# A change to a kernel

A Trainium2 kernel in raw Bass. Each change is traced through the code before it is run; then its result is given, and at the end why.

## The inputs

From the reference program:

~~~python
D_MODEL = 1024
BATCH = 1
SEQ = 256
DEPTH = 1
DEC_BATCH = 8
DEC_SEQ = 1
PAST_LEN = 2048
PAGE_SIZE = 128
POOL_WIDTH = D_MODEL // 2
POOL_GROUPS = 4
POOL_GROUP_DIM = POOL_WIDTH // POOL_GROUPS
POOL_WINDOWS = (2, 4, 8, 16)
POOL_HIST = max(POOL_WINDOWS) - 1
MLSTM_WIDTH = D_MODEL - POOL_WIDTH
MLSTM_HEADS = 4
HEAD_DIM = MLSTM_WIDTH // MLSTM_HEADS
CHUNK = 128
MIX_WIDTH = POOL_WIDTH + MLSTM_WIDTH
IN_COLS = POOL_WIDTH + 4 * MLSTM_WIDTH + 2 * MLSTM_HEADS
N_EXPERTS = 32
TOP_K = 4
D_FF = D_MODEL
SWIGLU_ALPHA = 1.702
SWIGLU_LIMIT = 7.0
MOE_BLOCK = 128
PLE_DIM = 256
DN_ALPHA = (2 * DEPTH) ** 0.25
DN_BETA = (8 * DEPTH) ** -0.25
LN_EPS = 1e-5
F32 = jnp.float32
kernel_name = 'hybrid_pool_mlstm_moe_deepnorm_step'
_drawn_inputs = setup_inputs
def setup_inputs(seed: int = 0) -> dict:
    key = jax.random.key(seed)
    ks = jax.random.split(key, 27)
    def nrm(k, shape, s):
        return s * jax.random.normal(k, shape, F32)
    H, dh = MLSTM_HEADS, HEAD_DIM
    return {
        'x_prompt': nrm(ks[0], (BATCH, SEQ, D_MODEL), 1.0),
        'x_sample': nrm(ks[1], (DEC_BATCH, DEC_SEQ, D_MODEL), 1.0),
        'state_pool': nrm(ks[2], (DEPTH, DEC_BATCH, POOL_HIST, POOL_WIDTH), 1.0),
        'state_mlstm_C': nrm(ks[3], (DEPTH, DEC_BATCH, H, dh, dh), 0.1),
        'state_mlstm_n': nrm(ks[4], (DEPTH, DEC_BATCH, H, dh), 0.1),
        'state_mlstm_m': nrm(ks[5], (DEPTH, DEC_BATCH, H), 0.5),
        'p_prompt': nrm(ks[6], (DEPTH, BATCH, SEQ, PLE_DIM), 1.0),
        'p_sample': nrm(ks[7], (DEPTH, DEC_BATCH, DEC_SEQ, PLE_DIM), 1.0),
        'w_in': nrm(ks[8], (DEPTH, D_MODEL, IN_COLS), D_MODEL ** -0.5),
        'b_i': nrm(ks[9], (DEPTH, H), 0.1),
        'b_f': jax.random.uniform(ks[10], (DEPTH, H), F32, 3.0, 6.0),
        'w_pool': nrm(ks[11], (DEPTH, POOL_GROUPS, POOL_GROUP_DIM, POOL_GROUP_DIM), POOL_GROUP_DIM ** -0.5),
        'pool_scale': 1.0 + nrm(ks[12], (DEPTH, POOL_WIDTH), 0.1),
        'mh_g': 1.0 + nrm(ks[13], (DEPTH, MLSTM_WIDTH), 0.1),
        'w_out': nrm(ks[14], (DEPTH, MIX_WIDTH, D_MODEL), DN_BETA * MIX_WIDTH ** -0.5),
        'ln1_g': 1.0 + nrm(ks[15], (DEPTH, D_MODEL), 0.1),
        'ln1_b': nrm(ks[16], (DEPTH, D_MODEL), 0.02),
        'w_router': nrm(ks[17], (DEPTH, D_MODEL, N_EXPERTS), D_MODEL ** -0.5),
        'b_router': nrm(ks[18], (DEPTH, N_EXPERTS), 0.01),
        'w_mlp1': nrm(ks[19], (DEPTH, N_EXPERTS, D_MODEL, 2 * D_FF), D_MODEL ** -0.5),
        'b_mlp1': nrm(ks[20], (DEPTH, N_EXPERTS, 2 * D_FF), 0.02),
        'w_mlp2': nrm(ks[21], (DEPTH, N_EXPERTS, D_FF, D_MODEL), DN_BETA * D_FF ** -0.5),
        'b_mlp2': nrm(ks[22], (DEPTH, N_EXPERTS, D_MODEL), 0.02),
        'ln2_g': 1.0 + nrm(ks[23], (DEPTH, D_MODEL), 0.1),
        'ln2_b': nrm(ks[24], (DEPTH, D_MODEL), 0.02),
        'w_ple': nrm(ks[25], (DEPTH, PLE_DIM, D_MODEL), DN_BETA * PLE_DIM ** -0.5),
        'w_ple_gate': nrm(ks[26], (DEPTH, D_MODEL, D_MODEL), D_MODEL ** -0.5),
    }
def setup_inputs(seed=0):
    import zlib
    import numpy as np
    out = dict(_drawn_inputs(seed))
    spreads = {}
    factors = {'b_router': 3.347, 'b_mlp1': 8.0, 'b_mlp2': 6.29, 'ln2_b': 2.974}
    for name, (base, spread) in spreads.items():
        noise = np.random.default_rng([zlib.crc32(name.encode()), seed]).standard_normal(out[name].shape)
        drawn = base * np.exp(spread * noise) if base else spread * noise
        out[name] = __import__('jax').numpy.asarray(drawn.astype(out[name].dtype))
    for name, factor in factors.items():
        out[name] = (out[name] * factor).astype(out[name].dtype)
    return out
~~~

## The kernel

This version passes the check below. Parts that the changes do not touch are left out, as marked.

~~~python
from contextlib import ExitStack
import numpy as np
import concourse.bass as bass
from concourse import mybir
F32 = mybir.dt.float32
BF16 = mybir.dt.bfloat16
I32 = mybir.dt.int32
U32 = mybir.dt.uint32
ALU = mybir.AluOpType
ACT = mybir.ActivationFunctionType
AX = mybir.AxisListType
P = 128
D = 1024
KD = D // P
SEQ = 256
SAMPLES = 8
TOK = SEQ + SAMPLES
CHUNKS = [(0, P), (P, P), (SEQ, SAMPLES)]
HEADS = 4
HD = 128
HIST = 15
WINDOWS = (2, 4, 8, 16)
STATES = SAMPLES * HEADS
EXPERTS = 32
TOPK = 4
FF = 1024
PLE = 256
# ... lines 28 to 33 stand in the diff
EPS = 1e-5
LIMIT = 7.0
SIG = 1.702
SLOTS = 16
SLOT = 2048
UNITS = 12
FIRST = 4
# ... lines 41 to 46 stand in the diff
C_HIST = C_EXP + EXPERTS
C_CNT = C_HIST + 4 * SAMPLES
C_RANK = C_CNT + 4 * 16
C_HALF = C_RANK + 3 * TOPK
# ... lines 51 to 56 left out
C_END = C_KIND + 2
# ... lines 58 to 70 left out
    for c, (t0, _) in enumerate(CHUNKS):
# ... lines 72 to 82 left out
def build(nc, consts, x_prompt, x_sample, state_pool, state_C, state_n, state_m, p_prompt, p_sample,
# ... lines 84 to 87 left out
    with ExitStack() as ctx:
        def sb(name, shape, dt=F32):
            return ctx.enter_context(nc.sbuf_tensor(name, shape, dt))
        sems = {}
        def sem(name):
            if name not in sems:
                sems[name] = ctx.enter_context(nc.semaphore(name))
            return sems[name]
        ctx.enter_context(nc.allow_non_contiguous_dma(reason="gate columns and small states"))
        ring = sb("ring", [P, SLOTS, SLOT])
        cst = sb("cst", [P, C_END])
# ... lines 99 to 104 left out
        wpool = sb("wpool", [P, 4, P])
        hist_mix = sb("hist_mix", [P, D])
# ... lines 107 to 110 left out
        srow = sb("srow", [STATES, 7, HD])
        scol = sb("scol", [P, 4, STATES])
        stat = sb("stat", [P, 64])
        bank = [ctx.enter_context(nc.psum_tensor(f"bank{b}", [P, 512], F32)) for b in range(8)]
        ident = cst[:, C_ID:C_ID + P]
        ones = cst[:, C_ONES:C_ONES + P]
        eps = cst[:, C_EPS:C_EPS + 1]
        xtok = xreg[:, :].rearrange("p (c d) -> p c d", c=3)
# ... lines 119 to 129 left out
        ROW_G, ROW_EMT, ROW_WK, ROW_SC = 0, 2, 4, 6
# ... lines 131 to 137 stand in the diff
        nout = small[0:HEADS, 36:37]
# ... lines 139 to 151 left out
        s_col = [stat[0:STATES, 2 + i:3 + i] for i in range(14)]
        (S_M0, S_LF, S_INTER, S_M, S_NM, S_DW, S_SC, S_EMT, S_QK, S_NQ, S_DEN, S_R, S_T, S_RSTD) = range(14)
# ... lines 154 to 162 left out
        scq = sb("scq", [P, STATES])[:, :]
# ... lines 164 to 173 stand in the diff
        qb = slots(12, 2, STATES * HD).rearrange("p (s k) -> p s k", s=STATES)
# ... lines 175 to 178 left out
        def part(n):
            off[0] += n
            return moe[:, off[0] - n:off[0]]
        info = part(6).rearrange("p (c v) -> p c v", c=3)
# ... lines 183 to 192 left out
        val_table = part(6 * TABLE).rearrange("p (c n v) -> p c n v", c=3, v=2)
# ... lines 194 to 211 stand in the diff
        x1T = xT
        q_row = nc.dram_tensor("q_row", (STATES, HD), F32).ap()
        k_row = nc.dram_tensor("k_row", (STATES, HD), F32).ap()
        ff_rows = nc.dram_tensor("ff_rows", (TOK * TOPK * 2, 512), F32).ap()
# ... lines 216 to 226 left out
        def unit_place(slot, u):
# ... lines 228 to 233 stand in the diff
            s = slot_of(body_unit)
            return sum(slot_of(v) == s for v in range(body_unit + 1))
        before = [2 if s < 4 else 1 if s < 10 else 0 for s in range(SLOTS)]
        @block.sync
        def _(sp):
            for c, (t0, n) in enumerate(CHUNKS):
                src = x_prompt[0, t0:t0 + n, :] if c < 2 else x_sample[:, 0, :]
                sp.dma_start(xtok[0:n, c, :], src).then_inc(sem(f"x_in{c}"), 16)
# ... lines 242 to 251 left out
            for g in range(3):
                rows_ = slice(g * EXPERTS, (g + 1) * EXPERTS)
                sp.dma_start(bsrc[rows_, 0:2 * FF], b_mlp1[0]).then_inc(sem("bias_in"), 16)
# ... lines 255 to 261 stand in the diff
# ... lines 262 to 265 left out
# ... lines 266 to 272 stand in the diff
            sp.dma_start(k_row, srow[:, SK, :]).then_inc(sem("qk_row"), 16)
            sp.wait_ge(sem("qk_row"), 32)
            sp.wait_ge(sem("bias_cast"), 3)
            sp.dma_start(kb, k_row.partition_broadcast(P)).then_inc(sem("kb_in"), 16)
# ... lines 277 to 279 left out
            for n in range(UNITS * STEP):
                s = slot_of(n)
                if n < UNITS:
                    if s < 10:
                        sp.wait_ge(sem("tile_ps"), 4 * (s // 2) + 4)
                    if s == 8:
                        sp.wait_ge(sem("mem_ps"), 2)
                        for c in range(2):
                            sp.dma_start(xtok[:, c, :], x_prompt[0, c * P:(c + 1) * P, :]).then_inc(sem("x_again"), 16)
# ... lines 289 to 306 left out
            npass = sp.value_load(extra[0:1, 0:1], min_val=0, max_val=PASSES - 1) + 1
# ... lines 308 to 312 left out
# ... lines 313 to 339 stand in the diff
        def _(pe):
# ... lines 341 to 356 left out
            last.then_inc(sem("gates_ps"), 1)
# ... lines 358 to 411 left out
            pe.matmul(bank[5][0:HEADS, 0:SEQ], ident[0:2 * HEADS, HEADS:2 * HEADS], gates[:, 0:SEQ],
# ... lines 413 to 419 stand in the diff
            pe.wait_ge(sem("rows_ready"), 1)
            for q in range(7):
                pe.transpose(bank[7][:, 4 * q:4 * q + 4], rows[:, q, :], ident[0:HEADS, 0:HEADS])
# ... lines 423 to 429 stand in the diff
# ... lines 430 to 432 left out
                pe.transpose(bank[6][0:STATES, i * HD:(i + 1) * HD], scol[:, i, :], ident).then_inc(sem("srow_ps"), 1)
# ... lines 434 to 445 left out
            for c in range(2):
# ... lines 447 to 453 stand in the diff
# ... lines 454 to 536 left out
            pe.transpose(bank[7][0:STATES, 0:P], scq, ident).then_inc(sem("scq_ps"), 1)
# ... lines 538 to 541 left out
            for h in range(HEADS):
                pe.transpose(bank[4][:, h * P:(h + 1) * P], CT[:, h, :], ident)
# ... lines 544 to 550 stand in the diff
                w = ring[:, k // 2, :].rearrange("p (k n) -> p k n", k=2)
# ... lines 552 to 566 left out
            for a in range(3):
                m = CHUNKS[a][1]
# ... lines 569 to 581 stand in the diff
# ... lines 582 to 587 left out
                for k in range(KD):
# ... lines 589 to 591 left out
# ... lines 592 to 598 stand in the diff
                gather()
                pe.wait_ge(sem("act_ready"), n + 1)
# ... lines 601 to 606 stand in the diff
                    pe.matmul(bank[4][BLOCK * h:BLOCK * (h + 1), :], sel[:, j % 2, :],
                              bias_parts[:, 2 * FF + 512 * h:2 * FF + 512 * h + 512], start=True, stop=False)
                for k in range(8):
# ... lines 610 to 618 left out
                    if k % 2 == 1:
# ... lines 620 to 625 stand in the diff
                for j in range(STEP):
# ... lines 627 to 655 stand in the diff
                    for k in range(4):
                        kk = 4 * half + k
# ... lines 658 to 672 stand in the diff
            counts = {}
            def step(ins, name="dve_chain"):
                counts[name] = counts.get(name, 0) + 1
                ins.then_inc(sem(name), 1)
                dve.wait_ge(sem(name), counts[name])
            TT = dve.tensor_tensor
            TS = dve.tensor_scalar
# ... lines 680 to 702 left out
            step(TT(s_spread.rearrange("g (b h) -> g b h", h=HEADS),
# ... lines 704 to 710 stand in the diff
# ... lines 711 to 731 left out
            step(STT(s_col[S_T], f_, -1.0, f_, ALU.mult, ALU.min), "soft_ready")
# ... lines 733 to 739 stand in the diff
# ... lines 740 to 781 left out
            step(TS(srow[:, SPROD, :], srow[:, SK, :], s_col[S_DW], None, ALU.mult))
# ... lines 783 to 789 stand in the diff
# ... lines 790 to 798 left out
            dve.engine_nop().then_inc(sem("vtok_done"), 1)
# ... lines 800 to 828 left out
            def mix_heads(c):
                dve.wait_ge(sem("hT_ps"), c + 1)
                dve.wait_ge(sem("tile_act"), 12)
                for h in range(HEADS):
                    ins = STT(mixT[:, 4 + h, c * P:(c + 1) * P], bank[6][:, h * P:(h + 1) * P], mhg[:, h:h + 1],
                              proj[:, T_O + h, c * P:(c + 1) * P], ALU.mult, ALU.mult)
                ins.then_inc(sem("hT_done"), 1)
# ... lines 836 to 847 left out
            step(TT(CT, CT, dec_b.unsqueeze(2).to_broadcast([P, HEADS, P]), ALU.mult))
# ... lines 849 to 855 stand in the diff
            step(STT(s_col[S_T], s_col[S_DEN], -1.0, s_col[S_DEN], ALU.mult, ALU.max))
# ... lines 857 to 861 left out
# ... lines 862 to 868 stand in the diff
                          proj[:, T_O + h, SEQ:TOK], ALU.mult, ALU.mult)
            ins.then_inc(sem("shT_done"), 1)
            def layer_norm(i, c, n, name):
                x = xtok[0:n, c, :]
                halves = [slice(0, 512), slice(512, 1024)]
                dve.wait_ge(sem("dve_chain"), counts["dve_chain"])
                step(dve.bn_aggr(ln_mv[0:n, :], ln_bn[0:n, :]), name + "_mv")
                for s in halves:
                    more(STT(x[:, s], x[:, s], ln_mv[0:n, 0:1], lnreg[0:n, s], ALU.subtract, ALU.mult))
                dve.wait_ge(sem(name + "_rstd"), i + 1)
                step(dve.reciprocal(ln_rstd[0:n, :], ln_rstd[0:n, :]))
                for h, s in enumerate(halves):
                    more(STT(x[:, s], x[:, s], ln_rstd[0:n, :], lnreg[0:n, D + 512 * h:D + 512 * h + 512],
                             ALU.mult, ALU.add), name + "_ready")
            def half_stats(n, half, x):
                more(dve.bn_stats(ln_bn[0:n, 6 * half:6 * half + 6], x))
# ... lines 885 to 941 left out
            def one_hot(n, parity):
                TT(onehot, cst[:, C_SLOT:C_SLOT + P].unsqueeze(1).to_broadcast([P, 3, P]),
                   pos_table[:, :, bass.ds(n, 1)].to_broadcast([P, 3, P]), ALU.is_equal).then_inc(sem("onehot_ready"), 1)
                dve.tensor_copy(info, val_table[:, :, bass.ds(n, 1), :].rearrange("p c o v -> p c (o v)"))\
# ... lines 946 to 957 stand in the diff
# ... lines 958 to 960 left out
                for q in range(2):
                    TS(glu[:, q, :], hb[q][:, 0, :], LIMIT, None, ALU.min).then_inc(sem("glu_ready"), 1)
                for q in range(2):
                    TS(lin[:, q, :], hb[q][:, 1, :], LIMIT, -LIMIT, ALU.min, ALU.max).then_inc(sem("lin_ready"), 1)
                dve.wait_ge(sem("lin_ready"), (n + 1) * 2)
                dve.wait_ge(sem("glu_ready"), (n + 1) * 2)
                STT(lin, lin, 1.0, glu, ALU.add, ALU.mult).then_inc(sem("h_read"), 1)
# ... lines 968 to 975 stand in the diff
            step(dve.tensor_reduce(gsum[:, 0:1], bank[4][:, 0:EXPERTS], AX.X, ALU.max))
            step(TS(gate4, cst[:, C_LIM:C_LIM + 4], gsum[:, 0:1], None, ALU.is_lt))
# ... lines 978 to 983 stand in the diff
# ... lines 984 to 986 left out
            for c, (t0, n) in enumerate(CHUNKS):
                dve.wait_ge(sem("pT_ps"), c + 1)
# ... lines 989 to 1015 stand in the diff
# ... lines 1016 to 1021 left out
            for g in (1, 3, 5):
                c = g // 2
                t0, n = CHUNKS[c]
# ... lines 1025 to 1027 left out
            act.wait_ge(sem("gates_ps"), 1)
            act.wait_ge(sem("gate_in"), 48)
            act.activation(gates[:, :], bank[6][0:2 * HEADS, 0:TOK], ACT.Identity, bias=gbias).then_inc(sem("gates_done"), 1)
            act.dma_start(srow[:, SN, :], state_n[0].rearrange("b h k -> (b h) k")).then_inc(sem("states_in"), 16)
            act.dma_start(s_col[S_M0], state_m.rearrange("o b h -> (b h) o")).then_inc(sem("states_in"), 16)
# ... lines 1033 to 1111 left out
            act.copy(urow[:, :], bank[7][0:HIST + SAMPLES, :]).then_inc(sem("cfin_done"), 1)
# ... lines 1113 to 1121 left out
            act.copy(ncol_out[:, :], bank[3][0:HEADS, 0:P]).then_inc(sem("cfin_done"), 1)
            act.copy(Cfin, bank[4][:, :].rearrange("p (h d) -> p h d", h=HEADS)).then_inc(sem("cfin_done"), 1)
            act.wait_ge(sem("s_mv_ready"), 1)
            root(s_col[S_RSTD], s_mv[:, 1:2], "h_rstd")
            def ln_root(i, c, name):
                n = CHUNKS[c][1]
                act.wait_ge(sem(name + "_mv"), i + 1)
# ... lines 1129 to 1136 stand in the diff
                             bank[6 + half][:, :].rearrange("p (k t) -> p k t", k=4)[:, :, 0:n])\
                       .then_inc(sem(name + "_done"), 1)
            def top_exp(i):
                n = CHUNKS[ORDER[i]][1]
                act.wait_ge(sem("top_ready"), i + 1)
                act.activation(gate4[0:n, :], top[0:n, 0:TOPK], ACT.Exp, bias=gsum[0:n, 0:1]).then_inc(sem("top_exp"), 1)
# ... lines 1143 to 1146 left out
                   .then_inc(sem("mix2_done"), 1)
# ... lines 1148 to 1183 stand in the diff
            def step(ins):
                chain[0] += 1
                ins.then_inc(sem("pool_chain"), 1)
                pool.wait_ge(sem("pool_chain"), chain[0])
            step(pool.memset(window[:, :, 0:16], 0.0))
            for g, w in enumerate(WINDOWS):
# ... lines 1190 to 1193 left out
                src, shift = 0, 1
                while shift < w:
                    step(pool.tensor_tensor(window[:, 1 - src, 16:], window[:, src, 16:],
                                            window[:, src, 16 - shift:16 + SEQ - shift], ALU.add))
                    src, shift = 1 - src, 2 * shift
# ... lines 1199 to 1207 left out
                step(pool.tensor_copy(ukeep[:, g, HIST:HIST + SAMPLES], u[:, SEQ:TOK]))
# ... lines 1209 to 1216 stand in the diff
            step(pool.tensor_tensor(Cst, Cst, scol[:, 0, :].unsqueeze(2).to_broadcast([P, STATES, HD]), ALU.mult))
            pool.wait_ge(sem("mem_ps"), 2)
            step(pool.memset(xtok[:, 2, :], 0.0))
            pool.dma_start(xtok[0:SAMPLES, 2, :], x_sample[:, 0, :]).then_inc(sem("x2_again"), 16)
# ... lines 1221 to 1223 left out
            step(pool.tensor_tensor(Cst, Cst, kb, ALU.add))
            pool.engine_nop().then_inc(sem("Cnew_done"), 1)
            pool.dma_start(C_sample[0].rearrange("b h v k -> v (b h) k"), Cst).then_inc(sem("C_out"), 16)
            pool.wait_ge(sem("cfin_done"), 3)
            pool.dma_start(pool_prompt[0, 0], urow[0:HIST, :]).then_inc(sem("small_out"), 16)
            pool.dma_start(pool_sample[0, :, HIST - 1, :], urow[HIST:HIST + SAMPLES, :]).then_inc(sem("small_out"), 16)
            pool.dma_start(C_prompt[0, 0].rearrange("h v k -> v h k"), Cfin).then_inc(sem("small_out"), 16)
            pool.dma_start(n_prompt[0, 0], ncol_out[:, :]).then_inc(sem("small_out"), 16)
# ... lines 1232 to 1239 stand in the diff
            pool.dma_start(lnreg[:, D:2 * D], ln2_b.partition_broadcast(P).rearrange("p o d -> p (o d)"))\
                .then_inc(sem("ln2_in"), 16)
            def expert(n, j):
                pool.wait_ge(sem("out_done"), n + 2)
# ... lines 1244 to 1254 stand in the diff
            npass = pool.value_load(extra[0:1, 0:1], min_val=0, max_val=PASSES - 1) + 1
# ... lines 1256 to 1276 left out
~~~

## The check

Each version is built for the chip and then run in the instruction-level simulator with its race detector on. The run must end, and the outputs must be finite and agree with the reference within bounds. A version can fail by a data race, a semaphore race, a deadlock, NaN or inf, wrong values, a read of memory that it has not written, or a refusal by the build. The simulator fills memory that was never written with NaN and refuses most reads of bytes that still belong to an earlier tile.

## Change 1, to the kernel above

~~~diff
--- before.py
+++ after.py
@@ -28,6 +28,7 @@
 BLOCK = 64
 PASSES = -(-TOK // BLOCK)
 STEP = 4
+BUFFERS = STEP
 TABLE = PASSES * EXPERTS + 2 * STEP
 FAR = 16384.0
 ALPHA = 2.0 ** 0.25
@@ -41,6 +42,7 @@
 COLUMNS_IN = (0, 512, 1024, 1536, 2048)
 T_U, T_Q, T_K, T_V, T_O = range(0, 20, 4)
 TILES = 20
+LAST_ORDER = (2, 0, 1)
 ORDER = (0, 2, 1)
 C_ID, C_CAUSAL, C_BEFORE, C_ONES, C_SLOT = 0, 128, 256, 384, 512
 C_EXP = 640
@@ -131,7 +133,6 @@
         maxdiag = [xreg[0:HEADS, 2048 + 512 * c:2560 + 512 * c].rearrange("p (h t) -> p h t", h=HEADS)
                    for c in range(2)]
         gates = sb("gates", [2 * HEADS, TOK])
-        fgate = sb("fgate", [HEADS, SEQ])
         gcol = small[:, 0:28]
         dec_b = small[:, 28:32]
         nstate = small[:, 32:36]
@@ -164,10 +165,11 @@
         s_spread = small[0:2 * HEADS, 54:86]
         ukeep = sb("ukeep", [P, 4, HIST + SAMPLES])
         urow = sb("urow", [HIST + SAMPLES, 4 * P])
-        SMALL_OUTS = 8
+        SMALL_OUTS = 6
         Cfin = window[:, :, :].rearrange("p a t -> p (a t)")[:, 0:512].rearrange("p (h d) -> p h d", h=HEADS)
         mix2 = hist_mix[0:SAMPLES, :]
         SQ, SK, SV, SN, SCQ, SY, SPROD = range(7)
+        fgate = srow[0:HEADS, SCQ:SCQ + 2, :].rearrange("h i d -> h (i d)")
         def slots(s, n, width):
             return ring[:, s:s + n, :].rearrange("p s f -> p (s f)")[:, 0:width]
         Cst = slots(10, 2, STATES * HD).rearrange("p (s k) -> p s k", s=STATES)
@@ -194,18 +196,19 @@
         mask = part(3 * EXPERTS).rearrange("p (c e) -> p c e", c=3)
         assert off[0] <= T_O * TOK
         onehot = part(3 * P).rearrange("p (c s) -> p c s", c=3)
-        xgT = part(512).rearrange("p (k s) -> p k s", k=KD)
+        xgT = part(512).rearrange("p (q h s) -> p q h s", q=4, h=2)
         glu = part(512).rearrange("p (q f) -> p q f", q=2)
         lin = part(512).rearrange("p (q f) -> p q f", q=2)
         sig = part(512).rearrange("p (q f) -> p q f", q=2)
         act_out = part(512)
         assert off[0] <= TILES * TOK
         mix_flat = mixT[:, :, :].rearrange("p k n -> p (k n)")
-        aT = mix_flat[:, 0:512].rearrange("p (m s) -> p m s", m=4)
-        eout = mix_flat[:, 512:1536].rearrange("p (b d) -> p b d", b=2)
+        eout = mix_flat[:, 0:BUFFERS * 512].rearrange("p (b d) -> p b d", b=BUFFERS)
+        aT = wpool[:, :, :]
+        xg = hist_mix[:, 0:512].rearrange("p (q d) -> p q d", q=4)
         sel = sb("sel", [3 * EXPERTS, 2, BLOCK], BF16)
-        egate = sb("egate", [P, 2])
-        erow = sb("erow", [P, 2], U32)
+        egate = sb("egate", [P, BUFFERS])
+        erow = sb("erow", [P, BUFFERS], U32)
         idx8 = sb("idx8", [P, 8], U32)
         extra = sb("extra", [P, 1], I32)
         wrout = sb("wrout", [P, KD, EXPERTS])
@@ -228,6 +231,8 @@
             if u < 8:
                 return ring[:, slot, :]
             return ring[:, slot, :].rearrange("p (a f) -> p a f", a=2)
+        def ff_sum(c):
+            return slots(10 + 2 * c, 2, 4096).rearrange("p (k d) -> p k d", k=TOPK)
         def slot_of(body_unit):
             return (FIRST + body_unit) % SLOTS
         def landings(body_unit):
@@ -255,7 +260,7 @@
                 sp.dma_start(bsrc[rows_, 2 * FF:3 * FF], b_mlp2[0]).then_inc(sem("bias_in"), 16)
             load_block(3)
             load_block(4)
-            sp.dma_start(Cst, state_C[0].rearrange("b h v k -> v (b h) k")).then_inc(sem("C_in"), 16)
+            sp.dma_start(Cst, state_C[0].rearrange("b h v k -> v (b h) k")).then_inc(sem("cq_in"), 16)
             def load_w_out(s):
                 sp.wait_ge(sem("tile_ps"), 4 * (s // 2) + 4)
                 sp.dma_start(ring[:, s, :].rearrange("p (k n) -> p k n", k=2),
@@ -266,7 +271,7 @@
             sp.wait_ge(sem("srow_ready"), 1)
             sp.dma_start(q_row, srow[:, SQ, :]).then_inc(sem("qk_row"), 16)
             sp.wait_ge(sem("qk_row"), 16)
-            sp.dma_start(qb, q_row.partition_broadcast(P)).then_inc(sem("qb_in"), 16)
+            sp.dma_start(qb, q_row.partition_broadcast(P)).then_inc(sem("cq_in"), 16)
             load_w_out(2)
             load_w_out(3)
             sp.wait_ge(sem("srow_ready"), 2)
@@ -313,27 +318,37 @@
             used = npass * (EXPERTS * UNITS)
             def wait_slot(s):
                 sp.wait_ge(sem("units_used"), used + ((s - FIRST) % SLOTS + 1 - SLOTS))
-            for i in range(4):
+            def load_gate_weights(i):
                 wait_slot(4 + i)
                 sp.dma_start(ring[:, 4 + i, :].rearrange("p (k n) -> p k n", k=2),
                              w_ple_gate[0, 256 * i:256 * i + 256, :].rearrange("(k p) n -> p k n", p=P))\
                   .then_inc(sem("wpg_in"), 16)
+            for i in range(3):
+                load_gate_weights(i)
             wait_slot(9)
             sp.dma_start(ring[:, 8, :].rearrange("p (k n) -> p k n", k=2),
-                         w_ple[0].rearrange("(k p) n -> p k n", p=P)).then_inc(sem("wple_in"), 16)
+                         w_ple[0].rearrange("(k p) n -> p k n", p=P)).then_inc(sem("ple_in"), 16)
             for c, (t0, n) in enumerate(CHUNKS):
                 src = p_prompt[0, 0, t0:t0 + n, :] if c < 2 else p_sample[0, :, 0, :]
-                sp.dma_start(ring[0:n, 9, c * PLE:(c + 1) * PLE], src).then_inc(sem("p_in"), 16)
-            sp.wait_ge(sem("rows_out"), npass * (16 * EXPERTS))
-            for c, (t0, n) in enumerate(CHUNKS):
-                sp.dma_start(slots(10 + 2 * c, 2, 4096)[0:n, :],
-                             ff_rows.rearrange("(t r) f -> t (r f)", r=2 * TOPK)[t0:t0 + n, :])\
-                  .then_inc(sem(f"ff_in{c}"), 16)
-            for c, (t0, n) in enumerate(CHUNKS):
-                sp.wait_ge(sem("y_done"), c + 1)
+                sp.dma_start(ring[0:n, 9, c * PLE:(c + 1) * PLE], src).then_inc(sem("ple_in"), 16)
+            for j in range(BUFFERS):
+                sp.wait_ge(sem(f"rows_out{j}"), npass * (16 * EXPERTS // STEP) + (16 if j >= 2 else 0))
+            for c in LAST_ORDER:
+                t0, n = CHUNKS[c]
+                if c == 1:
+                    load_gate_weights(3)
+                for part_ in range(2):
+                    sp.dma_start(ff_sum(c)[0:n, 2 * part_:2 * part_ + 2, :].rearrange("p k d -> p (k d)"),
+                                 ff_rows.rearrange("(t r) f -> t (r f)", r=2 * TOPK)
+                                 [t0:t0 + n, 2048 * part_:2048 * part_ + 2048]).then_inc(sem(f"ff_in{part_}{c}"), 16)
+            for i, c in enumerate(LAST_ORDER):
+                t0, n = CHUNKS[c]
                 dst = y_prompt[0, t0:t0 + n, :] if c < 2 else y_sample[:, 0, :]
-                sp.dma_start(dst, xtok[0:n, c, :]).then_inc(sem("y_out"), 16)
-            sp.wait_ge(sem("y_out"), 48)
+                for half in range(2):
+                    sp.wait_ge(sem("y_done"), 2 * i + half + 1)
+                    s = slice(512 * half, 512 * half + 512)
+                    sp.dma_start(dst[:, s], xtok[0:n, c, s]).then_inc(sem("y_out"), 16)
+            sp.wait_ge(sem("y_out"), 96)
             sp.wait_ge(sem("C_out"), 16)
             sp.wait_ge(sem("small_out"), 16 * SMALL_OUTS)
         @block.tensor
@@ -413,7 +428,7 @@
                       start=True, stop=True)
             pe.wait_ge(sem("spread_ready"), 1)
             pe.matmul(bank[5][0:STATES, SEQ:SEQ + 2], s_spread, cst[0:2 * HEADS, C_KIND:C_KIND + 2],
-                      start=True, stop=True).then_inc(sem("gsel_ps"), 1)
+                      start=True, stop=True).then_inc(sem("gates_ps"), 1)
             for t in range(1, 6):
                 project(t)
             pe.wait_ge(sem("hist_done"), 1)
@@ -423,7 +438,7 @@
             pe.matmul(bank[7][:, 28:32], ones[0:HEADS, :], ddiag, start=True, stop=True).then_inc(sem("gcol_ps"), 1)
             for c in range(2):
                 pe.matmul(bank[2 + c][:, :], ones[0:HEADS, :], maxdiag[c].rearrange("p h t -> p (h t)"),
-                          start=True, stop=True).then_inc(sem("max_ps"), 1)
+                          start=True, stop=True).then_inc(sem("scores_ps"), 1)
             def sample_rows(i):
                 pe.wait_ge(sem("scol_ready"), i + 1)
                 if i == 0:
@@ -447,7 +462,7 @@
                 for h in range(HEADS):
                     last = pe.matmul(bank[4 + c][:, h * P:(h + 1) * P], proj[:, T_K + h, c * P:(c + 1) * P],
                                      proj[:, T_Q + h, c * P:(c + 1) * P], start=True, stop=True)
-                last.then_inc(sem("score_ps"), 1)
+                last.then_inc(sem("scores_ps"), 1)
             pool_mix(0)
             project(14)
             pe.wait_ge(sem("sdiag_ready"), 1)
@@ -544,7 +559,7 @@
             pe.transpose(bank[3][0:HEADS, 0:P], nstate, ident).then_inc(sem("cfin_ps"), 1)
             pe.wait_ge(sem("sh_ready"), 1)
             pe.transpose(bank[7][:, P:P + STATES], srow[:, SY, :], ident[0:STATES, 0:STATES])\
-              .then_inc(sem("shT_ps"), 1)
+              .then_inc(sem("scq_ps"), 1)
             pe.wait_ge(sem("shT_done"), 1)
             pe.wait_ge(sem("cfin_done"), 3)
             for k in range(KD):
@@ -569,13 +584,17 @@
                 last = pe.matmul(bank[4][:, 0:EXPERTS], ones[0:m, :], mask[0:m, a, :], start=(a == 0), stop=(a == 2))
             last.then_inc(sem("pos_ps"), 1)
             def gather():
-                for c in range(3):
-                    pe.matmul(bank[5][:, 0:2], onehot[:, c, :], info[:, c, :], start=(c == 0), stop=(c == 2))
-                for k in range(KD):
-                    for c in range(3):
-                        last = pe.matmul(bank[2][:, k * BLOCK:(k + 1) * BLOCK], xtok[:, c, k * P:(k + 1) * P],
-                                         onehot[:, c, 0:BLOCK], start=(c == 0), stop=(c == 2))
+                for c, (_, n) in enumerate(CHUNKS):
+                    pe.matmul(bank[5][:, 0:2], onehot[0:n, c, :], info[0:n, c, :], start=(c == 0), stop=(c == 2))
+                for c, (_, n) in enumerate(CHUNKS):
+                    for h in range(2):
+                        last = pe.matmul(bank[2][BLOCK * h:BLOCK * (h + 1), :], onehot[0:n, c, 0:BLOCK],
+                                         xtok[0:n, c, 512 * h:512 * h + 512], start=(c == 0), stop=(c == 2))
                 last.then_inc(sem("gathered"), 1)
+            def turn_gathered():
+                for q in range(4):
+                    last = pe.transpose(bank[6][:, q * P:(q + 1) * P], xg[:, q, :], ident)
+                last.then_inc(sem("xgT_ps"), 1)
             def expert(n, j):
                 i4 = n - j
                 pe.wait_ge(sem("xg_done"), n * 3 + 3)
@@ -592,7 +611,7 @@
                     for q in range(2):
                         for t in range(2):
                             col = FF * t + 512 * q
-                            last = pe.matmul(bank[q][BLOCK * t:BLOCK * (t + 1), :], xgT[:, k, :],
+                            last = pe.matmul(bank[q][BLOCK * t:BLOCK * (t + 1), :], xgT[:, k % 4, k // 4, :],
                                              ring[:, s, col:col + 512], start=False, stop=(k == KD - 1))
                     last.then_inc(sem("units_used"), 1)
                 pe.wait_ge(sem("onehot_ready"), n * 3 + 6)
@@ -601,6 +620,8 @@
                 for m in range(4):
                     last = pe.transpose(bank[3][:, m * P:(m + 1) * P], act_out[:, m * P:(m + 1) * P], ident)
                 last.then_inc(sem("aT_ps"), 1)
+                pe.wait_ge(sem("xg_copied"), n + 2)
+                turn_gathered()
                 pe.wait_ge(sem("aT_done"), n + 1)
                 pe.wait_ge(sem("out_done"), n + 1)
                 for h in range(2):
@@ -620,6 +641,8 @@
                         last.then_inc(sem("units_used"), 1)
             pe.wait_ge(sem("onehot_ready"), 3)
             gather()
+            pe.wait_ge(sem("xg_copied"), 1)
+            turn_gathered()
             pe.wait_ge(sem("passes_ready"), 1)
             npass = pe.value_load(extra[0:1, 0:1], min_val=0, max_val=PASSES - 1) + 1
             with pe.Fori(0, npass * EXPERTS, STEP) as n:
@@ -627,29 +650,31 @@
                     expert(n + j, j)
             pe.wait_ge(sem("out_done"), npass * EXPERTS + 1)
             pe.wait_ge(sem("xg_done"), npass * (3 * EXPERTS) + 3)
-            pe.wait_ge(sem("p_in"), 48)
+            pe.wait_ge(sem("ple_in"), 64)
             for c, (t0, n) in enumerate(CHUNKS):
                 for k in range(2):
                     last = pe.transpose(bank[c][:, k * P:k * P + n],
                                         ring[0:n, 9, c * PLE + k * P:c * PLE + (k + 1) * P], ident[0:n, 0:n])
                 last.then_inc(sem("pT_ps"), 1)
-            pe.wait_ge(sem("wple_in"), 16)
             pT = ring[:, 9, 768:768 + 2 * TOK].rearrange("p (k n) -> p k n", k=2)
             wple_sb = ring[:, 8, :].rearrange("p (k n) -> p k n", k=2)
-            for c, (t0, n) in enumerate(CHUNKS):
-                pe.wait_ge(sem("pT_done"), c + 1)
+            for i, c in enumerate(LAST_ORDER):
+                t0, n = CHUNKS[c]
+                pe.wait_ge(sem("pT_done"), 3)
                 for half in range(2):
-                    g = 2 * c + half
+                    g = 2 * i + half
                     if g >= 2:
                         pe.wait_ge(sem("ple_done"), g - 1)
                     for k in range(2):
                         last = pe.matmul(bank[4 + half][0:n, :], pT[:, k, t0:t0 + n],
                                          wple_sb[:, k, half * 512:half * 512 + 512], start=(k == 0), stop=(k == 1))
                     last.then_inc(sem("ple_ps"), 1)
-            pe.wait_ge(sem("wpg_in"), 64)
-            for c, (t0, n) in enumerate(CHUNKS):
+            def gate_weights(k):
+                return ring[:, 4 + k // 2, :].rearrange("p (k n) -> p k n", k=2)[:, k % 2, :]
+            for i, c in enumerate(LAST_ORDER):
+                t0, n = CHUNKS[c]
                 for half in range(2):
-                    g = 2 * c + half
+                    g = 2 * i + half
                     pe.wait_ge(sem("ln2_ready"), g + 1)
                     if g >= 2:
                         pe.wait_ge(sem("x2T_done"), g - 1)
@@ -658,15 +683,22 @@
                         last = pe.transpose(bank[6 + half][:, k * P:k * P + n],
                                             xtok[0:n, c, kk * P:(kk + 1) * P], ident[0:n, 0:n])
                     last.then_inc(sem("x2T_ps"), 1)
-                pe.wait_ge(sem("x2T_done"), 2 * c + 2)
+                pe.wait_ge(sem("x2T_done"), 2 * i + 2)
+                pe.wait_ge(sem("wpg_in"), 64)
+                if c == 2:
+                    for k in range(KD):
+                        for q in range(4):
+                            last = pe.matmul(bank[3][32 * q:32 * q + n, 0:256], x1T[:, k, t0:t0 + n],
+                                             gate_weights(k)[:, 256 * q:256 * q + 256],
+                                             start=(k == 0), stop=(k == KD - 1))
+                    last.then_inc(sem("gate_ps"), 2)
+                    continue
+                pe.wait_ge(sem("ple_done"), 6)
                 for half in range(2):
-                    g = 2 * c + half
-                    if g >= 4:
-                        pe.wait_ge(sem("sig_done"), g - 3)
                     for k in range(KD):
-                        w = ring[:, 4 + k // 2, :].rearrange("p (k n) -> p k n", k=2)
-                        last = pe.matmul(bank[g % 4][0:n, :], x1T[:, k, t0:t0 + n],
-                                         w[:, k % 2, half * 512:half * 512 + 512], start=(k == 0), stop=(k == KD - 1))
+                        last = pe.matmul(bank[(0, 1, 2, 4)[2 * c + half]][0:n, :], x1T[:, k, t0:t0 + n],
+                                         gate_weights(k)[:, half * 512:half * 512 + 512],
+                                         start=(k == 0), stop=(k == KD - 1))
                     last.then_inc(sem("gate_ps"), 1)
         @block.vector
         def _(dve):
@@ -704,7 +736,7 @@
                     gates[:, SEQ:TOK].unsqueeze(2).to_broadcast([2 * HEADS, SAMPLES, HEADS]),
                     cst[0:2 * HEADS, C_HEAD:C_HEAD + STATES].rearrange("g (b h) -> g b h", h=HEADS), ALU.mult),
                  "spread_ready")
-            dve.wait_ge(sem("gsel_ps"), 1)
+            dve.wait_ge(sem("gates_ps"), 2)
             step(dve.tensor_copy(fgate[:, :], bank[5][0:HEADS, 0:SEQ]))
             step(STT(softp, fgate[:, :], -1.0, fgate[:, :], ALU.mult, ALU.min), "soft_ready")
             empty_tile(2)
@@ -733,7 +765,7 @@
             dve.wait_ge(sem("gcol_ps"), 1)
             step(dve.tensor_copy(small[:, 0:32], bank[7][:, 0:32]), "gcol_done")
             for c in range(2):
-                dve.wait_ge(sem("max_ps"), c + 1)
+                dve.wait_ge(sem("scores_ps"), c + 1)
                 for h in range(HEADS):
                     g0 = 4 * (ROW_G + c) + h
                     more(TS(decayed[:, c, h, :], bank[2 + c][:, h * P:(h + 1) * P], gcol[:, g0:g0 + 1], 0.0,
@@ -783,7 +815,7 @@
             step(STT(srow[:, SN, :], srow[:, SN, :], s_col[S_SC], srow[:, SPROD, :], ALU.mult, ALU.add), "sn_ready")
             step(TS(sdiag, ident[0:STATES, 0:STATES], s_col[S_SC], None, ALU.mult), "sdiag_ready")
             for c in range(2):
-                dve.wait_ge(sem("score_ps"), c + 1)
+                dve.wait_ge(sem("scores_ps"), c + 3)
                 more(TT(decayed[:, c], decayed[:, c], bank[4 + c][:, :].rearrange("p (h t) -> p h t", h=HEADS),
                         ALU.mult), "decayed_ready")
             empty_tile(14)
@@ -849,7 +881,6 @@
             step(TT(CT, CT, bank[4][:, :].rearrange("p (h d) -> p h d", h=HEADS), ALU.add))
             step(TT(nstate, nstate, dec_b, ALU.mult))
             step(TT(nstate, nstate, bank[3][:, 16:20], ALU.add), "ct_ready")
-            mix_heads(1)
             dve.wait_ge(sem("scq_ps"), 1)
             step(TS(srow[:, SCQ, :], bank[7][0:STATES, 0:P], s_col[S_SC], None, ALU.mult))
             step(STT(srow[:, SY, :], srow[:, SV, :], s_col[S_QK], srow[:, SCQ, :], ALU.mult, ALU.add))
@@ -862,7 +893,8 @@
             dve.wait_ge(sem("h_rstd"), 3)
             step(dve.reciprocal(s_col[S_RSTD], s_col[S_RSTD]))
             step(TS(srow[:, SY, :], srow[:, SY, :], s_mv[:, 0:1], s_col[S_RSTD], ALU.subtract, ALU.mult), "sh_ready")
-            dve.wait_ge(sem("shT_ps"), 1)
+            mix_heads(1)
+            dve.wait_ge(sem("scq_ps"), 2)
             for h in range(HEADS):
                 ins = STT(mixT[:, 4 + h, SEQ:TOK],
                           bank[7][:, P:P + STATES].rearrange("p (b h) -> p h b", h=HEADS)[:, h, :], mhg[:, h:h + 1],
@@ -946,12 +978,14 @@
                    .then_inc(sem("onehot_ready"), 1)
                 dve.tensor_copy(sel[:, parity, :], cst[0:3 * EXPERTS, bass.ds(n + C_SEL, 1)]
                                 .to_broadcast([3 * EXPERTS, BLOCK])).then_inc(sem("onehot_ready"), 1)
-            def gathered(n, parity):
+            def gathered(n, buffer):
                 dve.wait_ge(sem("gathered"), n + 1)
-                TS(erow[:, parity:parity + 1], bank[5][:, 0:1], 2.0, cst[:, C_HALF:C_HALF + 1], ALU.mult, ALU.add)\
+                TS(erow[:, buffer:buffer + 1], bank[5][:, 0:1], 2.0, cst[:, C_HALF:C_HALF + 1], ALU.mult, ALU.add)\
                     .then_inc(sem("xg_done"), 1)
-                dve.tensor_copy(egate[:, parity:parity + 1], bank[5][:, 1:2]).then_inc(sem("xg_done"), 1)
-                dve.tensor_copy(xgT, bank[2][:, :].rearrange("p (k s) -> p k s", k=KD)).then_inc(sem("xg_done"), 1)
+                dve.tensor_copy(egate[:, buffer:buffer + 1], bank[5][:, 1:2]).then_inc(sem("xg_done"), 1)
+            def turned(n):
+                dve.wait_ge(sem("xgT_ps"), n + 1)
+                dve.tensor_copy(xgT, bank[6][:, :].rearrange("p (q h s) -> p q h s", q=4, h=2)).then_inc(sem("xg_done"), 1)
             def expert(n, j):
                 dve.wait_ge(sem("gathered"), n + 1)
                 dve.wait_ge(sem("out_done"), n + 1)
@@ -968,8 +1002,9 @@
                 dve.wait_ge(sem("h_read"), n + 2)
                 dve.wait_ge(sem("sig_ready"), n + 1)
                 TT(act_out.rearrange("p (q f) -> p q f", q=2), lin, sig, ALU.mult).then_inc(sem("act_ready"), 1)
-                dve.wait_ge(sem("rows_left"), n + 1)
-                gathered(n + 1, (j + 1) % 2)
+                dve.wait_ge(sem("rows_left"), n + 2)
+                gathered(n + 1, (j + 1) % BUFFERS)
+                turned(n + 1)
             dve.wait_ge(sem("dve_chain"), counts["dve_chain"])
             dve.engine_nop().then_inc(sem("h_read"), 1)
             one_hot(0, 0)
@@ -978,6 +1013,7 @@
             step(dve.tensor_reduce(gsum[:, 1:2], gate4, AX.X, ALU.add))
             step(dve.tensor_copy(extra[:, :], gsum[:, 1:2]), "passes_ready")
             gathered(0, 0)
+            turned(0)
             dve.wait_ge(sem("passes_ready"), 1)
             npass = dve.value_load(extra[0:1, 0:1], min_val=0, max_val=PASSES - 1) + 1
             with dve.Fori(0, npass * EXPERTS, STEP) as n:
@@ -989,27 +1025,29 @@
                 dve.tensor_copy(pT[:, :, t0:t0 + n], bank[c][:, 0:2 * P].rearrange("p (k t) -> p k t", k=2)[:, :, 0:n])\
                    .then_inc(sem("pT_done"), 1)
             dve.wait_ge(sem("ln2_in"), 32)
-            for c, (t0, n) in enumerate(CHUNKS):
-                f = slots(10 + 2 * c, 2, 4096)[0:n, :].rearrange("p (k d) -> p k d", k=TOPK)
-                dve.wait_ge(sem(f"ff_in{c}"), 16)
-                step(TT(f[:, 0:2, :], f[:, 0:2, :], f[:, 2:4, :], ALU.add))
+            for i, c in enumerate(LAST_ORDER):
+                n = CHUNKS[c][1]
+                f = ff_sum(c)[0:n]
+                dve.wait_ge(sem(f"ff_in0{c}"), 16)
                 step(STT(xtok[0:n, c, :], xtok[0:n, c, :], ALPHA, f[:, 0, :], ALU.mult, ALU.add))
                 step(TT(xtok[0:n, c, :], xtok[0:n, c, :], f[:, 1, :], ALU.add))
+                dve.wait_ge(sem(f"ff_in1{c}"), 16)
+                step(TT(xtok[0:n, c, :], xtok[0:n, c, :], f[:, 2, :], ALU.add))
                 for half in range(2):
-                    half_stats(n, half, xtok[0:n, c, 512 * half:512 * half + 512])
-                layer_norm(c, c, n, "ln2")
+                    x = xtok[0:n, c, 512 * half:512 * half + 512]
+                    step(TT(x, x, f[:, 3, 512 * half:512 * half + 512], ALU.add))
+                    half_stats(n, half, x)
+                layer_norm(i, c, n, "ln2")
+            for i, c in enumerate(LAST_ORDER):
+                n = CHUNKS[c][1]
                 for half in range(2):
-                    dve.wait_ge(sem("x2T_ps"), 2 * c + half + 1)
-                    dve.tensor_copy(x1T[:, 4 * half:4 * half + 4, t0:t0 + n],
-                                    bank[6 + half][:, :].rearrange("p (k t) -> p k t", k=4)[:, :, 0:n])\
-                       .then_inc(sem("x2T_done"), 1)
-            for c, (t0, n) in enumerate(CHUNKS):
-                f = slots(10 + 2 * c, 2, 4096)[0:n, :].rearrange("p (k d) -> p k d", k=TOPK)
-                dve.wait_ge(sem("sig_done"), 2 * c + 2)
-                dve.wait_ge(sem("ple_done"), 2 * c + 2)
-                ple = ring[0:n, c, 0:D]
-                step(TT(f[:, 0, :], f[:, 0, :], ple, ALU.mult))
-                step(TT(xtok[0:n, c, :], xtok[0:n, c, :], f[:, 0, :], ALU.add), "y_done")
+                    s = slice(512 * half, 512 * half + 512)
+                    gate = ff_sum(c)[0:n, 0, s]
+                    dve.wait_ge(sem("sig_done"), 4 if c == 2 else 2 * i + half + 3)
+                    dve.wait_ge(sem("ple_done"), 2 * i + 2)
+                    dve.wait_ge(sem("x2T_ps"), 2 * i + 2)
+                    step(TT(gate, gate, ring[0:n, c, s], ALU.mult))
+                    step(TT(xtok[0:n, c, s], xtok[0:n, c, s], gate, ALU.add), "y_done")
         @block.scalar
         def _(act):
             act.dma_start(cst[:, :], consts).then_inc(sem("cst_in"), 16)
@@ -1129,8 +1167,8 @@
                 if i:
                     act.wait_ge(sem(name + "_ready"), 2 * i)
                 root(ln_rstd[0:n, :], ln_mv[0:n, 1:2], name + "_rstd")
-            def turned(i, name):
-                t0, n = CHUNKS[ORDER[i]]
+            def turned(i, c, name):
+                t0, n = CHUNKS[c]
                 for half in range(2):
                     act.wait_ge(sem(name + "_ps"), 2 * i + half + 1)
                     act.copy(x1T[:, 4 * half:4 * half + 4, t0:t0 + n],
@@ -1148,36 +1186,49 @@
             ln_root(1, 2, "ln1")
             ln_root(2, 1, "ln1")
             for i in range(3):
-                turned(i, "x1T")
+                turned(i, ORDER[i], "x1T")
                 top_exp(i)
             def expert(n, j):
                 act.wait_ge(sem("glu_ready"), n * 2 + 2)
                 act.activation(sig, glu, ACT.Sigmoid, scale=SIG).then_inc(sem("sig_ready"), 1)
+                act.wait_ge(sem("gathered"), n + 2)
+                act.copy(hist_mix[:, 0:512], bank[2][:, :]).then_inc(sem("xg_copied"), 1)
                 act.wait_ge(sem("aT_ps"), n + 1)
                 act.copy(aT, bank[3][:, :].rearrange("p (m s) -> p m s", m=4)).then_inc(sem("aT_done"), 1)
                 act.wait_ge(sem("units_used"), n * UNITS + UNITS)
                 act.wait_ge(sem("rows_left"), n + 1)
-                act.activation(eout[:, j % 2, :], bank[4][:, :], ACT.Copy, scale=egate[:, j % 2:j % 2 + 1])\
+                act.activation(eout[:, j, :], bank[4][:, :], ACT.Copy, scale=egate[:, j:j + 1])\
                    .then_inc(sem("out_done"), 1)
+            act.wait_ge(sem("gathered"), 1)
+            act.copy(hist_mix[:, 0:512], bank[2][:, :]).then_inc(sem("xg_copied"), 1)
             act.nop().then_inc(sem("out_done"), 1)
             act.wait_ge(sem("passes_ready"), 1)
             npass = act.value_load(extra[0:1, 0:1], min_val=0, max_val=PASSES - 1) + 1
             with act.Fori(0, npass * EXPERTS, STEP) as n:
                 for j in range(STEP):
                     expert(n + j, j)
-            for c, (t0, n) in enumerate(CHUNKS):
+            for i, c in enumerate(LAST_ORDER):
+                n = CHUNKS[c][1]
                 for half in range(2):
-                    act.wait_ge(sem("ple_ps"), 2 * c + half + 1)
+                    act.wait_ge(sem("ple_ps"), 2 * i + half + 1)
                     act.copy(ring[0:n, c, 512 * half:512 * half + 512], bank[4 + half][0:n, :])\
                        .then_inc(sem("ple_done"), 1)
-            for c, (t0, n) in enumerate(CHUNKS):
-                ln_root(c, c, "ln2")
-            for c, (t0, n) in enumerate(CHUNKS):
-                f = slots(10 + 2 * c, 2, 4096)[0:n, :]
+            for i, c in enumerate(LAST_ORDER):
+                ln_root(i, c, "ln2")
+                turned(i, c, "x2T")
+            for i, c in enumerate(LAST_ORDER):
+                n = CHUNKS[c][1]
+                act.wait_ge(sem("gate_ps"), 2 * i + 1)
+                gate = ff_sum(c)[0:n, 0, :]
+                if c == 2:
+                    for q in range(4):
+                        act.activation(gate[:, 256 * q:256 * q + 256], bank[3][32 * q:32 * q + n, 0:256], ACT.Sigmoid)\
+                           .then_inc(sem("sig_done"), 1)
+                    continue
                 for half in range(2):
-                    act.wait_ge(sem("gate_ps"), 2 * c + half + 1)
-                    act.activation(f[:, 512 * half:512 * half + 512], bank[(2 * c + half) % 4][0:n, :], ACT.Sigmoid)\
-                       .then_inc(sem("sig_done"), 1)
+                    act.wait_ge(sem("gate_ps"), 2 * i + half + 1)
+                    act.activation(gate[:, 512 * half:512 * half + 512],
+                                   bank[(0, 1, 2, 4)[2 * c + half]][0:n, :], ACT.Sigmoid).then_inc(sem("sig_done"), 1)
         @block.gpsimd
         def _(pool):
             chain = [0]
@@ -1209,8 +1260,7 @@
                 step(pool.tensor_tensor(u[:, SEQ:TOK], hs, u[:, SEQ:TOK], ALU.subtract))
                 step(pool.tensor_tensor(u[:, 0:SEQ], window[:, src, 16:], u[:, 0:SEQ], ALU.subtract))
                 pool.engine_nop().then_inc(sem("z_ready"), 1)
-            pool.wait_ge(sem("C_in"), 16)
-            pool.wait_ge(sem("qb_in"), 16)
+            pool.wait_ge(sem("cq_in"), 32)
             step(pool.tensor_tensor(qb, qb, Cst, ALU.mult))
             pool.engine_nop().then_inc(sem("scq_parts"), 1)
             pool.wait_ge(sem("sbc_done"), 1)
@@ -1232,8 +1282,8 @@
             pool.dma_start(m_prompt[0].rearrange("b h -> h b"), m2).then_inc(sem("small_out"), 16)
             pool.wait_ge(sem("sn_ready"), 1)
             pool.dma_start(n_sample[0].rearrange("b h k -> (b h) k"), srow[:, SN, :]).then_inc(sem("small_out"), 16)
-            pool.dma_start(m_sample.rearrange("o b h -> (b h) o"), s_col[S_M]).then_inc(sem("small_out"), 16)
-            pool.dma_start(pool_sample[0, :, 0:HIST - 1, :], state_pool[0, :, 1:HIST, :]).then_inc(sem("small_out"), 16)
+            pool.dma_start(m_sample.rearrange("o b h -> (b h) o"), s_col[S_M]).then_inc(sem("rows_out2"), 16)
+            pool.dma_start(pool_sample[0, :, 0:HIST - 1, :], state_pool[0, :, 1:HIST, :]).then_inc(sem("rows_out3"), 16)
             pool.wait_ge(sem("ln1_ready"), 6)
             pool.dma_start(lnreg[:, 0:D], ln2_g.partition_broadcast(P).rearrange("p o d -> p (o d)"))\
                 .then_inc(sem("ln2_in"), 16)
@@ -1244,11 +1294,13 @@
                 pool.wait_ge(sem("xg_done"), n * 3 + 3)
                 pool.sem_inc(sem("scatters"), 1)
                 pool.indirect_dma_start(out=ff_rows, out_offset=bass.IndirectOffsetOnAxis(
-                    ap=erow[:, j % 2:j % 2 + 1], axis=0), in_=eout[:, j % 2, :], in_offset=None,
-                    bounds_check=last_row, oob_is_err=False).then_inc(sem("rows_out"), 16)
-                pool.wait_ge(sem("rows_out"), n * 16 + 16)
+                    ap=erow[:, j:j + 1], axis=0), in_=eout[:, j, :], in_offset=None,
+                    bounds_check=last_row, oob_is_err=False).then_inc(sem(f"rows_out{j}"), 16)
+                k = (j - 2) % BUFFERS
+                pool.wait_ge(sem(f"rows_out{k}"), (n - j) * (16 // STEP) + 16)
                 pool.sem_inc(sem("rows_left"), 1)
-            pool.engine_nop().then_inc(sem("rows_left"), 1)
+            for _ in range(2):
+                pool.engine_nop().then_inc(sem("rows_left"), 1)
             pool.wait_ge(sem("passes_ready"), 1)
             last_row = pool.alloc_register("last_row")
             pool.reg_mov(last_row, TOK * TOPK * 2 - 1)
~~~

### Trace

1. The diff in order, no judgement.
 - New constants BUFFERS=4 and LAST_ORDER=(2,0,1).
 - `fgate` moves into `srow[0:4, 4:6, :]`. SMALL_OUTS goes from 8 to 6.
 - `xgT` becomes [q,h,s]. `eout` gets 4 buffers at `mix_flat[:, 0:2048]`, `aT` moves into `wpool`, and new `xg` lies in `hist_mix[:, 0:512]`. `egate` and `erow` widen to 4.
 - SP: `cq_in` merges C and q loads. `ple_in` merges w_ple and p. `rows_out0..3`, split `ff_in`, half-row outputs.
 - PE: `gates_ps`, `scores_ps`, `scq_ps` take over other names. `gather` writes bank 2 untransposed, and `turn_gathered` writes bank 6. The tail runs in LAST_ORDER, with bank 3 for the sample gate.
 - DVE: matching waits, `mix_heads(1)` later, `turned`, new tail.
 - ACT: copies of bank 2 to `hist_mix`, tail transposes, four sigmoids.
 - Pool: two small DMAs count on `rows_out2/3`; waits trail by two scatters.

2. Merged semaphores. `gates_ps` receives 1 from the projection and 1 from the `s_spread` matmul, both on PE; ACT waits 1 and DVE 2. `scores_ps` receives two from `maxdiag`, then two from the scores; DVE waits 1, 2, then 3, 4. `scq_ps` gets 1, then 2. The Trainium skill says matmuls complete in program order, so no increment can stand in for another. `cq_in` is waited at 32 and `ple_in` at 64 = 16+48, both full totals.

3. `fgate` alias: 2*128 = 256 columns on partitions 0..3. DVE writes it before `softp` reads it. Visible writes to SCQ and SY come after `ct_ready` and `scq_ps`, far beyond the gate chain. ACT's srow load touches only SN. Other srow writers stand in left-out lines.

4. `mix_heads(1)` now follows `sh_ready`. Could PE need `hT_done`=2 before giving `scq_ps` 1? The printed PE lines show only `sh_ready`, `shT_done` and `cfin_done` around there, and DVE still gives `hT_done` before `shT_done`. Lines 454 to 536 are left out, so nothing printed makes a cycle.

5. Aliased storage. mixT has 8*264 = 2112 columns, so 2048 fit. `wpool` is 4*128 = 512, exactly `aT`. ACT writes `aT` after `aT_ps`, behind every pool matmul on PE. `xg` covers part of `mix2`: ACT writes it after `gathered`≥1, which follows `onehot_ready` 3 from DVE, itself after the sample layer norm consumed `mix2`.

6. Gather arithmetic. For h=0,1 the output is bank 2 partitions 0..63 and 64..127, N=512; the groups interleave over c but occupy different quadrants, so `start` in one leaves the other's bits alone. All 128 rows are written before `act.copy`. Transposing block q puts (h,s) columns of feature 512h+128q+p into bank 6; k=4h+q gives `xgT[:, k % 4, k // 4, :]`. For k=5: q=1, h=1, feature 640, matching weight block 5.

7. Gather handshakes. Prologue: `gathered`=1, `xg_copied`=1, `xgT_ps`=1, `xg_done`=3. Expert 0: PE waits `xg_done` 3, runs up-matmuls, gathers (`gathered`=2), transposes `act_out`, waits `xg_copied` 2 and turns (`xgT_ps`=2). ACT waits `gathered` 2 after its sigmoid, copies, then waits `aT_ps` 1. DVE makes `act_ready` before waiting `xgT_ps` 2, so no cycle. For n=5 the numbers are 18, 7, 7, 7. Does DVE overwrite `xgT` under the matmuls? The turn follows them on PE, and DVE waits for it. Is bank 2 rewritten under ACT? PE waited `xg_copied` n+2 one expert earlier. Is bank 6 rewritten under DVE? `xg_done` 3n+3 precedes. The first bank 6 use follows ACT's x1T copies, since `xg_copied` comes later on ACT's FIFO queue.

8. Scatter buffers. Pool expert n=0, j=0 waits `rows_out2`≥16, given by the m_sample DMA; j=1 waits `rows_out3`≥16, from the pool_sample DMA; j=2 waits `rows_out0`≥16; j=3 `rows_out1`≥16. At n=4, j=0 needs `rows_out2`≥32 = 16 + scatter 2. Scatter 2 issues only after the first 16 was awaited, and scatter n+4 only after scatter n was awaited at n+2, so each semaphore has one DMA in flight. After pool expert m, `rows_left`=m+3. ACT waiting n+1 implies scatter n-4 done: same `eout` buffer. DVE waiting n+2 implies scatter n-3 done, the buffer (n+1)%4 of `erow`. `egate` is free by `out_done` n+1. The final totals are npass*128, plus 16 for j≥2: exact. The remaining small outputs number six.

9. Two scatters can now overlap on `ff_rows`. Do they collide? Rows are (token, k, half), distinct per expert entry, and padding is dropped by `bounds_check=last_row`, judging by FAR=16384. SP reads only after all four totals. A detector that took the whole tensor as written by each scatter would object; the printed addresses do not overlap.

10. Tail PE/ACT. `ple_done` g-1 guards banks 4 and 5. For chunk 2, i=0: `ln2_ready` 1,2; x2T; ACT copies (`x2T_done` 2). Bank 3 gets M=8 at partitions 0,32,64,96, each its own quadrant, so starts are independent; its old reader finished by `out_done`. `gate_ps` +2, then 3,4,5,6; ACT waits 1, then 3,4, 5,6. `sig_done` is 4, then 5..8; DVE waits 4, then 2i+half+3 = 5,6,7,8. Banks 0,1,2,4 are free by `pT_done` 3 and `ple_done` 6. An increment of 2 on a matmul is unusual: the Trainium skill lists compute increments as 1, without stating that 2 is refused.

11. Tail DVE. `ff_in0c` covers k=0,1 and `ff_in1c` k=2,3, one DMA each. ACT's gate overwrites f[:,0] only after `gate_ps`, which follows `ln2_ready` and so DVE's reads. DVE rewrites xtok after `x2T_ps` 2i+2. ACT's root(1) sits behind `turned(0)`, which needs only `ln2_ready` 2: no cycle. `y_done` reaches 6; `y_out` 6*16 = 96. `wpg_in` 64 includes the later slot 7 load, and SP waits for nothing of the tail before issuing it.

12. Weighing: no certain fault was found. Riskiest is the overlapping scatter with four buffers, closed by `pool.wait_ge(sem(f"rows_out{k}"), (n - j) * (16 // STEP) + 16)` with distinct rows. Lesser doubts are a conservative view of `ff_rows`, the increment of 2, and the unseen PE lines behind the moved `mix_heads(1)`. The forecast is a pass.

Verdict before the run: it passes the check (chance of passing: 70 in 100).

### Result

The version failed with a semaphore race.

~~~text
SemaphoreRace: Pool (I-3436) increments semaphore 244:rows_left from 2 to 3 and is not ordered after DVE (I-2706)'s wait for it >= 2, which can be met by Pool (I-3404) (incremented it to 2) and also by this update: on hardware the wait may pass after either.
~~~

## Trying a fix

The message concerns DVE's first `dve.wait_ge(sem("rows_left"), n + 2)`, a wait for 2 at n=0. Two `engine_nop` increments seed `rows_left`; I-3404 gives 2. I-3436 is the first `pool.sem_inc` of `rows_left` in Pool's `expert`, 2 to 3. Pool reaches it after `out_done` 2, but ACT waited only for `rows_left` 1 before giving that, so the second nop's increment was never observed. A sequencer increment need not follow an earlier engine instruction's completion, so 2 can be reached without the second nop. The change's second seed, with DVE's raised wait, set this off; formerly ACT's wait covered the only seed. Pool must observe each seed before incrementing again. Waiting there mends it once; raising ACT's wait would give up buffering. Later increments are all `sem_inc`, in program order.

~~~diff
--- before.py
+++ after.py
@@ -1300,6 +1300,7 @@
                 pool.wait_ge(sem(f"rows_out{k}"), (n - j) * (16 // STEP) + 16)
                 pool.sem_inc(sem("rows_left"), 1)
-            for _ in range(2):
+            for i in range(2):
                 pool.engine_nop().then_inc(sem("rows_left"), 1)
+                pool.wait_ge(sem("rows_left"), i + 1)
             pool.wait_ge(sem("passes_ready"), 1)
             last_row = pool.alloc_register("last_row")
~~~

Pool waits for 1 and then 2, both given by its own nops, so no cycle arises and every count stays. The increment to 3 then follows both increments that DVE's wait counted. The same holds for ACT's first wait against the second nop. The remaining risk is a fault hidden so far: overlapping scatters on `ff_rows`, a race in the rebuilt tail, or the detector's view of successive `sem_inc`. A pass is more likely than not. Chance of passing: 77 in 100.

The patched version passed the check.

The run confirms that ordering both seeds before Pool's first `sem_inc` removes the race, and that no further fault shows in the check; the patched version was not run on a chip. The patch makes the missing order, and so cures the race that the message reports. It gives up only Pool's freedom to run ahead of its two nops before the `passes_ready` wait. The four buffers and the waits that trail by two scatters stay. Pool need not itself wait for each seed, as the try has it: under the rule below it is enough that the increment to 3 is ordered after both seeds, or after DVE's wait.

## Why change 1 failed

The deciding rule is that of a wait for at least a count: an increment that the wait did not count is safe when it is ordered after the wait, or after the increments that the wait counted. The Trainium skill's page "PSUM — Partial Sum Buffer" supplies the other half: a sequencer's semaphore operation does not wait for earlier engine instructions to complete.

Likely only the checker objects: at n=0 the wait protects no earlier scatter, and a late nop only leaves the count lower.

The trace in hindsight. Step 8 went wrong. It computed "After pool expert m, `rows_left`=m+3" and checked that each threshold implies enough finished scatters. It assumed that the counts came in program order, and never asked whether the increment to 3 was ordered after DVE's wait or after both seeds. Step 12 then found no certain fault and forecast a pass, and its list of doubts leaves out `rows_left`.

Step 2 asked the right question of PE's counts and the DMA totals, but no step asked it of Pool's `rows_left`. The scatter arithmetic in step 8 recounts correctly. The overlapping scatters of step 9 and the increment of 2 in step 10 remain in the patched version, and the check reported neither.

To carry over. For every wait for at least a count, check that each increment that the wait does not count is ordered after the wait, or after the increments that it counts; look again when a change adds head-start increments or raises a threshold. A completion chain that proves only the first head-start increment does not cover the second.
